# A change to a kernel

A Trainium2 kernel in Tile for eight cores. Each change is traced through the code before it is run; then its result is given, and at the end why.

## The inputs

From the reference program:

~~~python
D_MODEL = 2048
BATCH = 1
SEQ = 256
DEPTH = 1
CHUNK = 64
HEAD_DIM = 128
D_MIX = D_MODEL
W_A = 6 * HEAD_DIM
W_B = 6 * HEAD_DIM
N_POOL_GROUPS = 4
POOL_WINDOWS = (2, 4, 8, 16)
G_C = HEAD_DIM
W_C = N_POOL_GROUPS * G_C
D_IN_TOT = 3 * W_A + 2 * W_B + W_C
K_SHORT = 3
K_CONFORMER = 31
K_FFN = 3
D_FF = 5632
RMS_EPS = 1e-6
LN_EPS = 1e-5
kernel_name = "hybrid_conv_pool_streaming_trunk"
_drawn_inputs = setup_float32
def setup_float32(seed: int = 0) -> dict:
    key = jax.random.key(0)
    ks = jax.random.split(key, 20)
    f32 = jnp.float32
    nrm = lambda k, shape, scale: jax.random.normal(k, shape, f32) * scale
    gain = lambda k, shape: 1.0 + 0.05 * jax.random.normal(k, shape, f32)
    return {
        "x": jax.random.normal(ks[0], (BATCH, SEQ, D_MODEL), f32),
        "norm_mix_pre": gain(ks[1], (DEPTH, D_MODEL)),
        "norm_mix_post": gain(ks[2], (DEPTH, D_MODEL)),
        "norm_ffn_pre": gain(ks[3], (DEPTH, D_MODEL)),
        "norm_ffn_post": gain(ks[4], (DEPTH, D_MODEL)),
        "w_in": nrm(ks[5], (DEPTH, D_MODEL, D_IN_TOT), D_MODEL ** -0.5),
        "conv_a_w": nrm(ks[6], (DEPTH, K_SHORT, W_A), K_SHORT ** -0.5),
        "conv_b_w": nrm(ks[7], (DEPTH, K_CONFORMER, W_B), K_CONFORMER ** -0.5),
        "conv_b_bias": nrm(ks[8], (DEPTH, W_B), 0.01),
        "ln_b_gain": gain(ks[9], (DEPTH, W_B)),
        "ln_b_bias": nrm(ks[10], (DEPTH, W_B), 0.01),
        "pool_w": nrm(ks[11], (DEPTH, N_POOL_GROUPS, G_C, G_C), G_C ** -0.5),
        "pool_scale": 1.0 + 0.1 * jax.random.normal(ks[12], (DEPTH, W_C), f32),
        "w_out": nrm(ks[13], (DEPTH, D_MIX, D_MODEL), D_MIX ** -0.5),
        "w_up": nrm(ks[14], (DEPTH, D_MODEL, 2 * D_FF), D_MODEL ** -0.5),
        "conv_ffn_w": nrm(ks[15], (DEPTH, K_FFN, 2 * D_FF), K_FFN ** -0.5),
        "conv_ffn_bias": nrm(ks[16], (DEPTH, 2 * D_FF), 0.01),
        "w_down": nrm(ks[17], (DEPTH, D_FF, D_MODEL), D_FF ** -0.5),
    }
def setup_float32(seed=0):
    import zlib
    import numpy as np
    out = dict(_drawn_inputs(seed))
    spreads = {}
    factors = {'conv_b_bias': 6.861, 'ln_b_gain': 2.693, 'ln_b_bias': 22.232, 'conv_ffn_bias': 6.916}
    for name, (base, spread) in spreads.items():
        noise = np.random.default_rng([zlib.crc32(name.encode()), seed]).standard_normal(out[name].shape)
        drawn = base * np.exp(spread * noise) if base else spread * noise
        out[name] = __import__('jax').numpy.asarray(drawn.astype(out[name].dtype))
    for name, factor in factors.items():
        out[name] = (out[name] * factor).astype(out[name].dtype)
    return out
def setup_inputs():
    return {k: jnp.asarray(v).astype(jnp.bfloat16) for k, v in setup_float32(0).items()}
~~~

## The kernel

This version passes the check below.

~~~python
import numpy as np
import concourse.bass as bass
from concourse import mybir
from concourse.masks import make_identity
BF = mybir.dt.bfloat16
F32 = mybir.dt.float32
ACTF = mybir.ActivationFunctionType
ALU = mybir.AluOpType
G = [list(range(8))]
ALL = ("core_a", "core_b", "hbm")
AG = "R p f -> S p R f"
def input_shard_spec():
    return {
        "w_out": (None, None, ALL),
        "w_down": (None, ALL, None),
        "norm_mix_post": (None, ALL),
        "conv_a_w": (None, None, ALL),
        "conv_b_w": (None, None, ALL),
        "conv_b_bias": (None, ALL),
        "ln_b_gain": (None, ALL),
        "ln_b_bias": (None, ALL),
    }
def tables():
    win = (2, 4, 8, 16)
    band = np.zeros((8, 128, 272), np.float32)
    tok = np.arange(256)
    for r in range(8):
        w = win[r // 2]
        d = tok[None, :] - tok[:, None]
        full = ((d >= 0) & (d < w)) / np.minimum(tok + 1, w)[None, :] - (d == 0)
        band[r, :, 0:144] = full[0:128, 0:144]
        band[r, :, 144:272] = full[128:256, 128:256]
    m = np.arange(128)[None, :]
    k = np.arange(128)[:, None]
    mask = (k // 8 == m // 8) / 2048.0
    selg = (np.arange(8)[:, None] == m % 8)
    return band.reshape(1024, 272), mask.astype(np.float32), selg.astype(np.float32)
N_DVE_TAPS = 6
def kernel(tc, ins, outs):
    nc = tc.nc
    ET = mybir.EngineType
    with (
        tc.sbuf_pool(name="sb", bufs=1) as sb,
        tc.sbuf_pool(name="tmp", bufs=3) as tp,
        tc.psum_pool(name="ps", bufs=1) as ps,
        tc.manual_schedule(engines={ET.SP, ET.PE, ET.DVE, ET.Activation}),
    ):
        body(tc, nc, ins, outs[0], sb, tp, ps)
def body(tc, nc, ins, out, sb, tp, ps):
    band_np, mask_np, selg_np = tables()
    band_d = nc.inline_tensor(band_np, name="band_c")
    mask_d = nc.inline_tensor(mask_np, name="mask_tok")
    selg_d = nc.inline_tensor(selg_np, name="sel_gain")
    mm, dma, tr = nc.tensor.matmul, nc.sync.dma_start, nc.tensor.transpose
    act_, tt, ts = nc.scalar.activation, nc.vector.tensor_tensor, nc.vector.tensor_scalar
    stt, vcopy = nc.vector.scalar_tensor_tensor, nc.vector.tensor_copy
    MUL, ADD, SUB = ALU.mult, ALU.add, ALU.subtract
    TS = [slice(0, 128), slice(128, 256)]
    def bank(i, shape, dtype=F32, name="pb"):
        return ps.tile(shape, dtype, name=name, tag=f"bank{i}")
    def tile(shape, dtype, name, tag=None):
        return sb.tile(shape, dtype, name=name, tag=tag or name)
    def exchange(stream, *moves):
        with tc.collective(replica_groups=G, shared_outs=[d for d, _, _ in moves], sems=1, stream=stream) as cc:
            (recv,) = cc.sems
            n = 0
            for d, src, pat in moves:
                n += cc.remote_dma_broadcast_einops(d, src, remote_sem=recv, **pat)
            cc.wait_inc(recv, n, acquire=[d for d, _, _ in moves])
    GATHER = dict(repeat=AG)
    gate = [None]
    def after(d, first):
        tc.add_manual_dep(d.ins, first.ins.name,
                          mybir.DependencyInfo(mybir.DependencyClass.Sync, mybir.DependencyReason.DATA),
                          reason="order work that is not urgent behind work that is")
    def load(out, in_):
        d = dma(out=out, in_=in_)
        if gate[0] is not None:
            after(d, gate[0])
            gate[0] = None
        return d
    def powm(dst, v, eps=None):
        n = v.shape[-1]
        if eps is not None:
            e = tp.tile([128, 2], F32, name="pe")
            ts(e[:, 0:n], v, eps, None, ADD)
            v = e[:, 0:n]
        nc.gpsimd.tensor_tensor(dst, v, half[:, 0:n], ALU.pow)
    x_in = ins["x"][0]
    w_in = ins["w_in"][0].rearrange("(k p) c -> p k c", p=128)
    x_sb = tile([128, 2, 2048], BF, "x_sb", "xbig")
    for h in range(2):
        for T in range(2):
            load(out=x_sb[:, T, 1024 * h:1024 * h + 1024], in_=x_in[TS[T], 1024 * h:1024 * h + 1024])
    pid = nc.sync.partition_id()
    pidv = nc.vector.partition_id()
    ones = tile([128, 128], BF, "ones")
    nc.vector.memset(ones[:], 1.0)
    VAL, GATE, CG, V, B, C = range(6)
    wi = [tile([128, 16, 64 if i == C else 96], BF, f"wi{i}", f"ws{i}") for i in range(6)]
    def load_in(i, off):
        for h in range(2):
            load(out=wi[i][:, 8 * h:8 * h + 8, :], in_=w_in[:, 8 * h:8 * h + 8, bass.ds(pid * 96 + off, 96)])
    base16 = tile([128, 16], BF, "base16")
    sel = tile([128, 8, 128], BF, "sel")
    vr0 = tile([16, 128], BF, "vr0")
    vrb = tile([31, 96], BF, "vrb")
    vr1 = tile([28, 128], BF, "vr1")
    nc.vector.memset(vr1[:], 0.0)
    nc.scalar.dma_start(out=vr0[:], in_=ins["norm_mix_pre"][0].rearrange("(k p) -> k p", p=128))
    nc.scalar.dma_start(out=vrb[:], in_=ins["conv_b_w"][0])
    w_out = ins["w_out"][0]
    woc = tile([128, 4, 256], BF, "woc")
    pw = tile([128, 4, 128], BF, "pw")
    wo = tile([128, 8, 2, 256], BF, "wo")
    band = tile([128, 272], F32, "band")
    load_in(VAL, 2304)
    load_in(GATE, 3072)
    load_in(CG, 768)
    load_in(V, 1536)
    load(out=pw[:], in_=ins["pool_w"][0].rearrange("g c d -> c g d"))
    load(out=woc[:], in_=w_out[1536:2048, :].rearrange("(g p) c -> p g c", p=128))
    load(out=wi[C][:], in_=w_in[:, :, bass.ds(pid * 64 + 3840, 64)])
    load_in(B, 0)
    w_up = ins["w_up"][0].rearrange("(r j p) c -> p j r c", p=128, j=2)
    wu = tile([128, 16, 2, 640], BF, "wu")
    def load_up(c0, c1, ns):
        for n in ns:
            for g in range(2):
                load(out=wu[:, n:n + 2, g, c0:c1],
                     in_=w_up[:, n // 8, n % 8:n % 8 + 2, bass.ds(pid * 704 + g * 5632 + c0, c1 - c0)])
    load_up(0, 256, range(0, 2, 2))
    dum = tile([1, 1], F32, "dum")
    act_(dum[:], ones[0:1, 0:1], ACTF.Silu)
    ident = tile([128, 128], BF, "ident")
    make_identity(nc, ident[:])
    def warm(n, b=7):
        wm = bank(b, [128, 128], name="wm")
        for _ in range(n):
            mm(wm[:], ones[:], ones[:], start=True, stop=True)
    warm(12)
    for dst, src in ((vr1[20:21, 0:96], ins["conv_b_bias"][:, :]),
                     (vr1[18:19, 0:96], ins["ln_b_gain"][:, :]),
                     (vr1[19:20, 0:96], ins["ln_b_bias"][:, :]),
                     (vr1[21:24, 0:96], ins["conv_a_w"][0]),
                     (vr1[0:16, :], ins["norm_ffn_pre"][0].rearrange("(k p) -> k p", p=128)),
                     (vr1[16:18, :], ins["norm_mix_post"][0].rearrange("(k p) -> k p", p=128)),
                     (vr1[24:28, :], ins["pool_scale"][0].rearrange("(k p) -> k p", p=128))):
        nc.gpsimd.dma_start(out=dst, in_=src)
    ident32 = tile([128, 128], F32, "ident32")
    vcopy(ident32[:], ident[:])
    ones32 = tile([128, 128], F32, "ones32")
    nc.vector.memset(ones32[:], 1.0)
    mean1 = tile([128, 1], BF, "mean1")
    nc.vector.memset(mean1[:], 1.0 / 2048)
    half = tile([128, 2], F32, "half")
    nc.vector.memset(half[:], -0.5)
    epsv = tile([128, 8], F32, "epsv")
    nc.vector.memset(epsv[:], 1e-6 / 8)
    eps = tile([128, 1], F32, "eps")
    nc.vector.memset(eps[:], 1e-6)
    cB = tile([96, 286], BF, "cB")
    nc.vector.memset(cB[:, 0:30], 0.0)
    cA = tile([96, 258], BF, "cA")
    nc.vector.memset(cA[:, 0:2], 0.0)
    xT = tile([128, 16, 256], BF, "xT")
    xg = tile([128, 16, 256], BF, "xg", "xgh")
    g0 = tile([128, 16], BF, "g0")
    ssx = tile([128, 2], F32, "ssx")
    r1 = tile([128, 2], F32, "r1")
    wBf = tile([96, 31], F32, "wBf")
    wB = tile([96, 31], BF, "wB")
    dB = tile([96, 31, 96], BF, "dB")
    nd = N_DVE_TAPS
    ss4 = tile([128, 2, 2], F32, "ss4")
    def build_dB(j0, j1):
        nc.gpsimd.tensor_tensor(
            dB[:, j0:j1, :], ident[0:96, 0:96].unsqueeze(1).broadcast_to([96, j1 - j0, 96]),
            wB[:, j0:j1].unsqueeze(2).broadcast_to([96, j1 - j0, 96]), MUL)
    pv0 = bank(6, [128, 16], BF, name="pv0")
    tr(pv0[:], vr0[:], ident[0:16, 0:16])
    vcopy(g0[:], pv0[:])
    jx = tile([128, 1024], BF, "jx", "rc0")
    pts = []
    for h in range(2):
        for T in range(2):
            ks = slice(8 * h, 8 * h + 8)
            act_(jx[:], x_sb[:, T, 1024 * h:1024 * h + 1024], ACTF.Square, scale=2048 ** -0.5,
                 accum_out=ss4[:, T, h:h + 1])
            pt = bank(2 * T + h, [128, 8, 128], BF, name=f"pt{T}{h}")
            for i in range(8):
                k = 8 * h + i
                tr(pt[:, i, :], x_sb[:, T, 128 * k:128 * k + 128], ident[:])
            pts.append((ks, T, pt))
            if T == 1 and h == 0:
                pvb = bank(7, [96, 31], BF, name="pvb")
                tr(pvb[:], vrb[:], ident[0:31, 0:31])
                ts(wBf[:], pvb[:], 0.5, None, MUL)
                vcopy(wB[:, 0:15], wBf[:, 0:15])
                build_dB(nd, 15)
            if T == 1 and h == 1:
                nc.vector.scalar_tensor_tensor(ssx[:], ss4[:, :, 0], 1e-6, ss4[:, :, 1], ADD, ADD)
                powm(r1[:], ssx[:])
                vcopy(wB[:, 15:31], wBf[:, 15:31])
                build_dB(15, 23)
                build_dB(23, 31)
            tt(xg[:, ks, TS[T]], pt[:], g0[:, ks].unsqueeze(2).broadcast_to([128, 8, 128]), MUL)
    def copy_x(some):
        for ks, T, pt in some:
            act_(xT[:, ks, TS[T]], pt[:], ACTF.Copy)
    copy_x(pts[:2])
    def mm_in(i, p, ks):
        for k in ks:
            mm(p[:], wi[i][:, k, :], xg[:, k, :], start=(k == 0), stop=(k == 15))
    L, H = range(8), range(8, 16)
    p_val = bank(5, [96, 256], name="p_val")
    p_gate = bank(6, [96, 256], name="p_gate")
    warm(6)
    mm_in(VAL, p_val, L)
    mm_in(GATE, p_gate, L)
    mm_in(VAL, p_val, H)
    dg = tile([128, 2, 128], F32, "dg")
    r1b = tile([128, 256], F32, "r1b")
    for T in range(2):
        ts(dg[:, T, :], ident32[:], r1[:, T:T + 1], None, MUL)
    pr = bank(4, [128, 256], name="pr")
    mm(pr[:], ones32[:], dg[:].rearrange("p t f -> p (t f)"), start=True, stop=True)
    mm_in(GATE, p_gate, H)
    p_c = bank(0, [96, 256], name="p_c")
    mm_in(CG, p_c, range(6))
    pv1 = bank(7, [128, 28], BF, name="pv1")
    tr(pv1[:], vr1[:], ident[0:28, 0:28])
    mm_in(CG, p_c, range(6, 12))
    act_(r1b[:], pr[:], ACTF.Copy)
    copy_x(pts[2:3])
    r1q = tile([96, 256], F32, "r1q")
    vs = tile([96, 256], F32, "vs")
    tt(vs[:], p_val[:], r1b[0:96, :], MUL)
    gs = tile([96, 256], F32, "gs")
    tt(gs[:], p_gate[:], r1b[0:96, :], MUL)
    th = tile([96, 256], F32, "th")
    act_(th[:], gs[:], ACTF.Tanh, scale=0.5)
    act_(r1q[:], r1b[0:96, :], ACTF.Square)
    copy_x(pts[3:])
    vc = tile([128, 28], F32, "vc")
    vcopy(vc[:], pv1[:])
    lng, lnb, cbb = vc[0:96, 18:19], vc[0:96, 19:20], vc[0:96, 20:21]
    dA = tile([96, 3, 96], BF, "dA")
    stt(cB[:, 30:286], th[:], 1.0, vs[:], ADD, MUL)
    acc = tile([96, 256], F32, "acc")
    for j in range(nd):
        for T in range(2):
            o = 128 * T + j
            if j == 0:
                ts(acc[:, TS[T]], cB[:, o:o + 128], wBf[:, 0:1], cbb, MUL, ADD)
            else:
                stt(acc[:, TS[T]], cB[:, o:o + 128], wBf[:, j:j + 1], acc[:, TS[T]], MUL, ADD)
    p_cb = [bank(2 + T, [96, 128], name=f"p_cb{T}") for T in range(2)]
    for T in range(2):
        for j in range(nd, 31):
            o = 128 * T + j
            mm(p_cb[T][:], dB[:, j, :], cB[:, o:o + 128], start=(j == nd), stop=(j == 30))
    yb = tile([96, 256], BF, "yb")
    sqb = tile([96, 256], BF, "sqb")
    p_v = bank(1, [96, 256], name="p_v")
    p_st = bank(5, [128, 4], name="p_st")
    p_yt = [bank(4, [128, 96], BF, name="p_yt0"), bank(7, [128, 96], BF, name="p_yt1")]
    stb = tile([128, 4], F32, "stb")
    stb_all = tile([128, 8, 4], F32, "stb_all")
    cs = tile([96, 256], F32, "cs")
    p_pw = bank(6, [128, 4, 128], BF, name="p_pw")
    mm_in(CG, p_c, range(12, 16))
    for T in range(2):
        tt(yb[:, TS[T]], p_cb[T][:], acc[:, TS[T]], ADD)
        act_(sqb[:, TS[T]], yb[:, TS[T]], ACTF.Square)
        tr(p_yt[T][:], yb[:, TS[T]], ident[0:96, 0:96])
        mm(p_st[:, 2 * T:2 * T + 1], yb[:, TS[T]], ones[0:96, 0:1], start=(T == 0), stop=True, skip_group_check=True)
        mm(p_st[:, 2 * T + 1:2 * T + 2], sqb[:, TS[T]], ones[0:96, 0:1], start=False, stop=True,
           skip_group_check=True)
    last = vcopy(stb[:], p_st[:])
    exchange("sb", (stb_all[:], stb[:], GATHER))
    tt(cs[:], p_c[:], r1q[:], MUL)
    for j in range(3):
        ts(dA[:, j, :], ident[0:96, 0:96], vc[:, 21 + j:22 + j][0:96], None, MUL)
    for g in range(4):
        tr(p_pw[:, g, :], pw[:, g, :], ident[:])
    p_u = bank(2, [128, 2, 64], name="p_u")
    for T in range(2):
        for k in range(16):
            mm(p_u[:, T, :], xg[:, k, TS[T]], wi[C][:, k, :], start=(T == 0 and k == 0), stop=(k == 15),
               skip_group_check=True)
    uT = tile([128, 2, 64], BF, "uT")
    mm_in(V, p_v, range(9))
    gate[0] = last
    load(out=band[:], in_=band_d[bass.ds(pid * 128, 128), :])
    for j in (1, 0):
        load(out=wo[0:96, :, j, :], in_=w_out[768 * j:768 * (j + 1), :].rearrange("(r p) c -> p r c", p=96))
    load_up(0, 256, range(2, 4, 2))
    pwT = tile([128, 4, 128], BF, "pwT")
    act_(pwT[:], p_pw[:], ACTF.Copy)
    bandb = tile([128, 272], BF, "bandb")
    wosc = tile([128, 4, 256], BF, "wosc")
    for g in range(4):
        ts(wosc[:, g, :], woc[:, g, :], vc[:, 24 + g:25 + g], None, MUL)
    for T in range(2):
        act_(uT[:, T, :], p_u[:, T, :], ACTF.Copy, scale=r1[:, T:T + 1])
    wpo = tile([128, 4, 256], BF, "wpo")
    for i, b in ((0, 6), (1, 5)):
        p_w = bank(b, [128, 2, 256], name=f"p_w{i}")
        for g in range(2):
            mm(p_w[:, g, :], pwT[:, 2 * i + g, :], wosc[:, 2 * i + g, :], start=(g == 0), stop=True,
               skip_group_check=True)
        act_(wpo[:, 2 * i:2 * i + 2, :], p_w[:], ACTF.Copy)
    for j in (1, 0):
        for e in range(2):
            q = 64 * e + 32 * j
            load(out=wo[96:128, e:8:2, j, :], in_=wpo[q:q + 32, :, :])
    mm_in(V, p_v, range(9, 16))
    st4 = tile([128, 4], F32, "st4")
    nc.vector.tensor_reduce(st4[:], stb_all[:].rearrange("p r s -> p s r"), mybir.AxisListType.X, ADD)
    ms = tile([128, 2], F32, "ms")
    ts(ms[:], st4[:, 0:4:2], 1.0 / 768, None, MUL)
    e2 = tile([128, 2], F32, "e2")
    ts(e2[:], st4[:, 1:4:2], 1.0 / 768, 1e-5, MUL, ADD)
    m2 = tile([128, 2], F32, "m2")
    tt(m2[:], ms[:], ms[:], MUL)
    var = tile([128, 2], F32, "var")
    tt(var[:], e2[:], m2[:], SUB)
    rl = tile([128, 2], F32, "rl")
    powm(rl[:], var[:])
    vcopy(bandb[:], band[:])
    yA = tile([128, 256], BF, "yA")
    yB = tile([128, 256], BF, "yB")
    p_po = bank(3, [64, 256], name="p_po")
    mm(p_po[:, 0:144], uT[:, 0, :], bandb[:, 0:144], start=True, stop=False, skip_group_check=True)
    mm(p_po[:, 128:256], uT[:, 1, :], bandb[:, 144:272], start=False, stop=True, skip_group_check=True)
    act_(yB[96:128, :], p_po[32:64, :], ACTF.Copy)
    yns, yB_all, yA_all = [], [], []
    for T in range(2):
        yn = tp.tile([128, 96], BF, name="yn")
        ts(yn[:], p_yt[T][:], ms[:, T:T + 1], rl[:, T:T + 1], SUB, MUL)
        yns.append(yn)
    tt(cA[:, 2:258], p_v[:], cs[:], MUL)
    cvs = tile([96, 256], F32, "cvs")
    for T in range(2):
        p_yn = bank(7 if T else 4, [96, 128], BF, name=f"p_yn{T}")
        tr(p_yn[:], yns[T][:], ident[:])
        act_(yB[0:96, TS[T]], p_yn[:], ACTF.Silu, scale=lng, bias=lnb)
        yB_all.append(tile([128, 8, 128], BF, f"yB_all{T}", f"ryB{T}"))
        exchange(f"yb{T}", (yB_all[T][:], yB[:, TS[T]], GATHER))
    act_(yA[96:128, :], p_po[0:32, :], ACTF.Copy)
    act_(dum[:], yA[96:97, 0:1], ACTF.Sqrt, scale=0.0, bias=eps[96:97, :])
    p_ca = bank(0, [96, 256], name="p_ca")
    for j in range(3):
        mm(p_ca[:], dA[:, j, :], cA[:, j:j + 256], start=(j == 0), stop=(j == 2))
    tt(cvs[:], p_ca[:], r1b[0:96, :], MUL)
    p_b = [bank(6 if T else 1, [96, 128], name=f"p_b{T}") for T in range(2)]
    for T in range(2):
        for k in range(16):
            mm(p_b[T][:], wi[B][:, k, :], xg[:, k, TS[T]], start=(k == 0), stop=(k == 15))
    gown = tile([128, 2], F32, "gown")
    vcopy(gown[:], vc[:, bass.ds(pidv * 2, 2)])
    gpg = tile([128, 2], F32, "gpg")
    tt(gpg[:], gown[:], vc[:, 16:18], MUL)
    xg2 = tile([128, 16, 256], BF, "xg2", "xbig")
    def scale_x(ns):
        for n in ns:
            k = 2 * (n % 8) + n // 8
            ts(xg2[:, n, :], xT[:, k, :], vc[:, k:k + 1], None, MUL)
    scale_x(range(0, 2))
    for T in range(2):
        last = tt(yA[0:96, TS[T]], p_b[T][:], cvs[:, TS[T]], MUL)
        ya = tile([128, 8, 128], BF, f"yA_all{T}", f"ryA{T}")
        exchange(f"ya{T}", (ya[:], yA[:, TS[T]], GATHER))
        yA_all.append(ya)
    cf = tile([4, 2, 704], BF, "cf")
    cfw = ins["conv_ffn_w"][0].rearrange("j (g c) -> j g c", g=2)
    cfb = ins["conv_ffn_bias"].rearrange("j (g c) -> j g c", g=2)
    load(out=cf[0:3, :, :], in_=cfw[:, :, bass.ds(pid * 704, 704)])
    load(out=cf[3:4, :, :], in_=cfb[:, :, bass.ds(pid * 704, 704)])
    selg32 = tile([8, 128], F32, "selg32")
    load(out=selg32[:], in_=selg_d[:, :])
    grow = tile([8, 256], BF, "grow")
    load(out=grow[:], in_=ins["norm_ffn_post"][0].rearrange("(u f) -> u f", f=256))
    gate[0] = last
    load_up(0, 256, range(4, 8, 2))
    scale_x(range(2, 16))
    xTo = tile([128, 2, 256], BF, "xTo")
    act = tile([128, 6, 256], BF, "act", "dB")
    wd = [tile([128, 2048], BF, f"wd{k}", f"ws{k}") for k in range(6)]
    p_z = [bank(2 + T, [128, 2, 128], name=f"p_z{T}") for T in range(2)]
    def mm_out(half_, T, j, rs):
        yall = yB_all if half_ else yA_all
        for r in rs:
            mm(p_z[T][:, j, :], wo[:, r, half_, 128 * j:128 * j + 128], yall[T][:, r, :],
               start=(half_ == 1 and r == 0 and j == 0), stop=(half_ == 0 and r == 7), skip_group_check=True)
    warm(4)
    for half_, T, j in ((1, 0, 0), (1, 0, 1), (0, 0, 0), (0, 0, 1)):
        mm_out(half_, T, j, range(8))
    gz = tile([128, 2, 2, 128], BF, "gz")
    zsend = tile([128, 2, 2, 128], BF, "zsend")
    sqz = tile([128, 2, 2, 128], BF, "sqz")
    z_all, sz_all = [], []
    rz = tile([128, 2], F32, "rz")
    rzb = [tile([128, 128], BF, f"rzb{T}") for T in range(2)]
    dzs = []
    between = []
    def row_scale(T, meanwhile=None):
        st = tile([128, 1], F32, f"szs{T}")
        jk8 = tp.tile([128, 8], F32, name="jk8")
        stt(jk8[:], sz_all[T][:].rearrange("p r s -> p (r s)"), 1.0, epsv[:], MUL, ADD, accum_out=st[:])
        sv = tile([128, 1], F32, f"sv{T}")
        act_(sv[:], st[:], ACTF.Sqrt)
        if meanwhile:
            between.append(meanwhile())
        nc.vector.reciprocal(rz[:, T:T + 1], sv[:])
    def row_diag(T):
        dz = tp.tile([128, 128], BF, name="dz")
        ts(dz[:], ident[:], rz[:, T:T + 1], None, MUL)
        dzs.append(dz)
    def row_bcast(T):
        p_r = bank(6 + T, [128, 128], name=f"p_r{T}")
        mm(p_r[:], ones[:], dzs[T][:], start=True, stop=True)
        vcopy(rzb[T][:], p_r[:])
    for T in range(2):
        z_all.append([tile([128, 8, 128], BF, f"z_all{T}{j}") for j in range(2)])
        sz_all.append(tile([128, 8, 1], F32, f"stz_all{T}"))
        act_(sqz[:, T], p_z[T][:], ACTF.Square)
        if T == 0:
            mm_out(1, 1, 0, range(7))
        else:
            row_diag(0)
            warm(8, 1)
            row_bcast(0)
            for j in range(2):
                last = act_(zsend[:, T, j, :], p_z[T][:, j, :], ACTF.Copy, scale=gpg[:, j:j + 1])
        p_s = bank(5, [128, 1], name=f"p_s{T}")
        stz = tile([128, 1], F32, f"stz{T}")
        for j in range(2):
            mm(p_s[:], sqz[:, T, j, :], mean1[:], start=(j == 0), stop=(j == 1))
        vcopy(stz[:], p_s[:])
        if T == 0:
            ts(zsend[:, T, 0, :], p_z[T][:, 0, :], gpg[:, 0:1], None, MUL)
            act_(zsend[:, T, 1, :], p_z[T][:, 1, :], ACTF.Copy, scale=gpg[:, 1:2])
            mm_out(1, 1, 0, range(7, 8))
            mm_out(1, 1, 1, range(8))
            mm_out(0, 1, 0, range(8))
            mm_out(0, 1, 1, range(8))
        sm = (sz_all[T][:], stz[:], GATHER)
        zm = [(z_all[T][j][:], zsend[:, T, j, :], GATHER) for j in range(2)]
        if T == 0:
            exchange("sz0", sm)
            exchange("z0", *zm)
            vcopy(xTo[:], xT[:, bass.ds(pidv * 2, 2), :])
            selg = tile([8, 128], BF, "selg")
            vcopy(selg[:], selg32[:])
            with nc.allow_low_precision("zeros and ones"):
                nc.vector.tensor_reduce(base16[:], ident[:].rearrange("p (r a) -> p a r", a=16),
                                        mybir.AxisListType.X, ADD)
            row_scale(0)
        else:
            exchange("z1", *zm, sm)
            for t in (act[64:128, 5, :], wd[5][64:128, :], sel[:]):
                after(nc.gpsimd.memset(t, 0.0), last)
    gate[0] = last
    load_up(0, 256, range(8, 16, 2))
    load_up(256, 640, range(0, 16, 2))
    wuc = tile([128, 16, 128], BF, "wuc", "xT")
    for j in range(2):
        for g in range(2):
            load(out=wuc[:, 8 * j:8 * j + 8, 64 * g:64 * g + 64],
                 in_=w_up[:, j, :, bass.ds(pid * 704 + g * 5632 + 640, 64)])
    xo = tile([128, 2, 256], BF, "xo", "pw")
    xf = x_in.rearrange("t (u f) -> (t u) f", f=256)
    for T in range(2):
        load(out=xo[:, T, :], in_=xf[bass.ds(pid * 128 + T * 1024, 128), :])
    mask = tile([128, 128], F32, "mask")
    load(out=mask[:], in_=mask_d[:, :])
    w_dn = ins["w_down"][0]
    for k in range(6):
        kp = 128 if k < 5 else 64
        load(out=wd[k][0:kp, :], in_=w_dn[128 * k:128 * k + kp, :])
    sq2 = tile([128, 2, 2, 2, 128], BF, "sq2", "woc")
    for T in range(2):
        for j in range(2):
            act_(gz[:, T, j, :], p_z[T][:, j, :], ACTF.Copy, scale=vc[:, 16 + j:17 + j])
        act_(sq2[:, T, 0], gz[:, T], ACTF.Square)
    p_s2 = bank(5, [128, 4], name="p_s2")
    st2 = tile([128, 4], F32, "st2")
    st2_all = tile([128, 8, 4], F32, "st2_all")
    h = tile([128, 16, 256], BF, "h", "xgh")
    p_up = {i: bank(i, [128, 2, 256], name=f"p_up{i}") for i in range(2)}
    def up_mm(i, n, t0, t1, first):
        rhs = h[:, n, t0:t1]
        if i < 5:
            for g in range(2):
                mm(p_up[i][:, g, t0:t1], wu[:, n, g, 128 * i:128 * i + 128], rhs,
                   start=(first and g == 0), stop=(n == 15), skip_group_check=True)
        else:
            mm(p_up[i][:, 0, t0:t1], wuc[:, n, :], rhs, start=first, stop=(n == 15), skip_group_check=True)
    def make_hz(T, n0, n1):
        hz = tp.tile([128, 4, 128], BF, name="hz")
        j = n0 // 8
        tt(hz[:, 0:n1 - n0, :], z_all[T][j][:, n0 - 8 * j:n1 - 8 * j, :],
           rzb[T][:].unsqueeze(1).broadcast_to([128, n1 - n0, 128]), MUL)
        return T, n0, n1, hz
    def add_x(T, n0, n1, hz):
        tt(h[:, n0:n1, TS[T]], hz[:, 0:n1 - n0, :], xg2[:, n0:n1, TS[T]], ADD)
    def make_h(*blocks):
        for b in [make_hz(*b) for b in blocks]:
            add_x(*b)
    def up_block(T, ns):
        for n in ns:
            for i in range(2):
                up_mm(i, n, 128 * T, 128 * T + 128, T == 0 and n == 0)
    warm(12, 1)
    make_h((0, 0, 2), (0, 2, 4))
    up_block(0, range(0, 4))
    make_h((0, 4, 8))
    up_block(0, range(4, 8))
    row_scale(1, lambda: make_hz(0, 8, 12))
    act_(dum[:], ones[0:1, 0:1], ACTF.Silu)
    row_diag(1)
    add_x(*between[0])
    row_bcast(1)
    p_cw = bank(4, [128, 11, 4], BF, name="p_cw")
    for i in range(5):
        for g in range(2):
            tr(p_cw[:, 2 * i + g, :], cf[:, g, 128 * i:128 * i + 128], ident[0:4, 0:4])
    for g in range(2):
        tr(p_cw[64 * g:64 * g + 64, 10, :], cf[:, g, 640:704], ident[0:4, 0:4])
    cw = tile([128, 11, 4], F32, "cw")
    act_(cw[:], p_cw[:], ACTF.Copy)
    p_g = bank(2, [128, 256], name="p_g")
    mm(p_g[:], selg[:], grow[:], start=True, stop=True)
    gpost = tile([128, 256], F32, "gpost")
    act_(gpost[:], p_g[:], ACTF.Copy)
    warm(2, 3)
    up_block(0, range(8, 10))
    make_h((1, 0, 4))
    for T in range(2):
        tt(sq2[:, T, 1], gz[:, T], xTo[:, :, TS[T]], MUL)
    up_block(1, range(0, 4))
    for T in range(2):
        for q in range(2):
            for j in range(2):
                mm(p_s2[:, 2 * q + T:2 * q + T + 1], sq2[:, T, q, j, :], mean1[:],
                   start=(T == 0 and q == 0 and j == 0), stop=(j == 1), skip_group_check=True)
    make_h((1, 4, 8))
    sent = vcopy(st2[:], p_s2[:])
    exchange("s2", (st2_all[:], st2[:], GATHER))
    up_block(0, range(10, 12))
    up_block(1, range(4, 8))
    make_h((0, 12, 16), (1, 8, 12))
    up_block(0, range(12, 16))
    up_block(1, range(8, 12))
    t4 = tile([128, 4], F32, "t4")
    nc.vector.tensor_reduce(t4[:], st2_all[:].rearrange("p r s -> p s r"), mybir.AxisListType.X, ADD)
    q1 = tile([128, 2], F32, "q1")
    tt(q1[:], t4[:, 0:2], rz[:], MUL)
    stt(q1[:], t4[:, 2:4], 2.0, q1[:], MUL, ADD)
    tt(q1[:], q1[:], rz[:], MUL)
    tt(q1[:], q1[:], ssx[:], ADD)
    rx = tile([128, 2], F32, "rx")
    powm(rx[:], q1[:])
    make_h((1, 12, 16))
    dx = tile([128, 2, 128], BF, "dx")
    for T in range(2):
        ts(dx[:, T, :], ident[:], rx[:, T:T + 1], None, MUL)
    up_block(1, range(12, 14))
    p_x = bank(6, [128, 256], name="p_x")
    mm(p_x[:], ones[:], dx[:].rearrange("p t f -> p (t f)"), start=True, stop=True)
    rxb = tile([128, 256], F32, "rxb")
    act_(rxb[:], p_x[:], ACTF.Copy)
    up_block(1, range(14, 16))
    for u in range(8):
        after(nc.gpsimd.tensor_copy(sel[:, u, u::8], base16[:]), sent)
    x2 = tile([128, 2, 256], F32, "x2", "wosc")
    zos, zts = [], []
    for T in range(2):
        gzr = tp.tile([128, 2, 128], BF, name="gzr")
        tt(gzr[:], gz[:, T], rzb[T][:].unsqueeze(1).broadcast_to([128, 2, 128]), MUL)
        p_zt = bank(7 - T, [128, 256], BF, name=f"p_zt{T}")
        for j in range(2):
            tr(p_zt[:, 128 * j:128 * j + 128], gzr[:, j, :], ident[:])
        zt = tile([128, 256], BF, f"zt{T}")
        act_(zt[:], p_zt[:], ACTF.Copy)
        zts.append(zt)
        zos.append(tile([128, 256], BF, f"zo{T}"))
    exchange("zo", *[(zos[T][:], zts[T][:], dict(rearrange="R (S a) f -> S (a R) f")) for T in range(2)])
    def gate_a(i):
        u = []
        p = p_up[i]
        for g in range(2 if i < 5 else 1):
            ci = 2 * i + g
            us = tp.tile([128, 256], BF, name=f"us{g}")
            c = tp.tile([128, 256], F32, name=f"cv{g}")
            tt(us[:], p[:, g, :], rxb[:], MUL)
            act_(c[:], us[:], ACTF.Identity, scale=cw[:, ci, 2:3], bias=cw[:, ci, 3:4])
            u.append((us, c, ci))
        return u
    def gate_b(i, u):
        for d in (1, 2):
            for us, c, ci in u:
                stt(c[:, d:256], us[:, 0:256 - d], cw[:, ci, 2 - d:3 - d], c[:, d:256], MUL, ADD)
        kp = 128 if i < 5 else 64
        sg = tp.tile([128, 256], BF, name="sg")
        act_(sg[0:kp, :], u[0][1][0:kp, :], ACTF.Silu)
        return sg
    def gate_c(i, u, sg):
        if i < 5:
            nc.gpsimd.tensor_tensor(act[:, i, :], sg[:], u[1][1][:], MUL)
        else:
            tt(act[0:64, 5, :], sg[0:64, :], u[0][1][64:128, :], MUL)
    for i in range(2, 6):
        p_up[i] = bank(i, [128, 2, 256], name=f"p_up{i}")
        for n in range(16):
            up_mm(i, n, 0, 256, n == 0)
    pend = None
    for i in range(6):
        u = gate_a(i)
        if pend is not None:
            gate_c(*pend)
        pend = (i, u, gate_b(i, u))
    for T in range(2):
        tt(x2[:, T, :], zos[T][:], xo[:, T, :], ADD)
    gate_c(*pend)
    act_(dum[:], act[0:1, 5, 255:256], ACTF.Sqrt, scale=0.0, bias=eps[0:1, :])
    banks = [[6, 7, 0, 1], [2, 3, 4, 5]]
    oa = tile([128, 2, 8, 256], BF, "oa", "xgh")
    recvs = []
    pds = {}
    def down(T, c, ks):
        for k in ks:
            mm(pds[T, c][:], act[:, k, TS[T]], wd[k][:, 512 * c:512 * c + 512], start=(k == 0), stop=(k == 5))
    lastz = [None]
    def evac(T, u, src, eng=None):
        zs = tile([128, 256], BF, f"zs{T}{u}", f"zs{u}")
        lastz[0] = act_(zs[:], src, ACTF.Copy) if u % 2 == 0 or T == 1 and u not in (3, 5) else vcopy(zs[:], src)
        return u, zs
    def send(T, c):
        return [evac(T, 2 * c + v, pds[T, c][:, 256 * v:256 * v + 256]) for v in range(2)]
    pzs, sss, fos = {}, {}, {}
    def sum_up(T):
        if T == 0:
            pz = tile([128, 256], F32, "pz0")
            nc.vector.tensor_reduce(pz[:], recvs[T][:].rearrange("p r f -> p f r"), mybir.AxisListType.X, ADD)
        else:
            pz = bank(6, [128, 256], name=f"pz{T}")
            for u in range(8):
                mm(pz[:], sel[:, u, :], recvs[1][u // 7][:, u % 7, :], start=(u == 0), stop=(u == 7))
        ss = tile([128, 1], F32, f"ss{T}")
        jk = tile([128, 256], BF, f"jk{T}")
        act_(jk[:], pz[:], ACTF.Square, accum_out=ss[:])
        fo = tile([128, 256], F32, f"fo{T}")
        tt(fo[:], pz[:], gpost[:], MUL)
        sss[T], fos[T] = ss, fo
    def normed(T):
        pq = bank(0, [128, 1], name=f"pq{T}")
        mm(pq[:], mask[:], sss[T][:], start=True, stop=True)
        rv = tile([128, 1], F32, f"rv{T}")
        act_(rv[:], pq[:], ACTF.Sqrt, bias=eps[:])
        ro = tile([128, 1], F32, f"ro{T}")
        nc.vector.reciprocal(ro[:], rv[:])
        og = tile([128, 256], BF, f"og{T}")
        stt(og[:], fos[T][:], ro[:], x2[:, T, :], MUL, ADD)
        return og
    def store(T, p0, p1):
        return nc.sync.dma_start(
            out=out[0][128 * T:128 * T + 128, :].rearrange("(r a) (u f) -> (a u) r f", r=8, f=256)[p0:p1],
            in_=oa[p0:p1, T])
    def send_all(T, zz, cc, recv):
        n = 0
        for u, zs in zz:
            if T == 0:
                dst, pat = recvs[0][u::8, :, :], "R (S a) f -> S a R f"
            else:
                dst, pat = recvs[1][u // 7][:, u % 7, :], "R (S a) f -> S (R a) f"
            n += cc.remote_dma_broadcast_einops(dst, zs[:], remote_sem=recv, rearrange=pat)
        return n
    for T in range(2):
        recvs.append(tile([128, 8, 256], BF, "recv0", "rc0") if T == 0 else
                     [tile([128, 7, 256], BF, "recv1a", "rc1"), tile([128, 1, 256], BF, "recv1b")])
        for c in range(4):
            pds[T, c] = bank(banks[T][c], [128, 512], name=f"p_dn{T}{c}")
        if T == 0:
            for c in range(4):
                down(0, c, range(4))
            with tc.collective(replica_groups=G, shared_outs=[recvs[0][:]], sems=1, stream="dn0") as cc:
                (recv,) = cc.sems
                tot = 0
                for c in range(4):
                    down(0, c, (4, 5))
                    tot += send_all(0, send(0, c), cc, recv)
                cc.wait_inc(recv, tot, acquire=[recvs[0][:]])
    down(1, 0, range(6))
    early = send(1, 0)
    sum_up(0)
    down(1, 1, range(6))
    early += send(1, 1)
    with tc.collective(replica_groups=G, shared_outs=[t[:] for t in recvs[1]], sems=2, stream="dn1") as cc:
        recv, recvb = cc.sems
        tot = send_all(1, early, cc, recv)
        down(1, 2, range(6))
        tot += send_all(1, send(1, 2), cc, recv)
        for v, p in ((0, pds[1, 3]), (1, bank(7, [128, 512], name="p_dn14"))):
            for k in range(6):
                o = 1536 + 256 * v
                mm(p[:, 0:256], act[:, k, TS[1]], wd[k][:, o:o + 256], start=(k == 0), stop=(k == 5))
            zz = [evac(1, 6 + v, p[:, 0:256], nc.scalar)]
            if v == 0:
                og = normed(0)
                tot += send_all(1, zz, cc, recv)
            else:
                totb = send_all(1, zz, cc, recvb)
        cc.wait_inc(recv, tot, acquire=[recvs[1][0][:]])
        cc.wait_inc(recvb, totb, acquire=[recvs[1][1][:]])
    for q in range(2):
        exchange(f"oa0{q}", (oa[64 * q:64 * q + 64, 0], og[64 * q:64 * q + 64, :], GATHER))
    warm(6, 1)
    for q in range(2):
        store(0, 64 * q, 64 * q + 64)
    sum_up(1)
    og = normed(1)
    for q in range(4):
        exchange(f"oa1{q}", (oa[32 * q:32 * q + 32, 1], og[32 * q:32 * q + 32, :], GATHER))
    for q in range(4):
        store(1, 32 * q, 32 * q + 32)
~~~

## The check

Each version is built for the chip and then run in the instruction-level simulator with its race detector on. The run must end, and the outputs must be finite and agree with the reference within bounds. A version can fail by a data race, a semaphore race, a deadlock, NaN or inf, wrong values, a read of memory that it has not written, or a refusal by the build. The simulator fills memory that was never written with NaN and refuses most reads of bytes that still belong to an earlier tile. Tile gives a tile its slot at its first write; tiles of one tag take their slots in the order in which the code first writes them, while other ready work may be reordered; a deadlock over slots is found when the kernel is built.

## Change 1, to the kernel above

~~~diff
--- before.py
+++ after.py
@@ -1,3 +1,4 @@
+import ml_dtypes
 import numpy as np
 import concourse.bass as bass
 from concourse import mybir
@@ -34,7 +35,7 @@
     k = np.arange(128)[:, None]
     mask = (k // 8 == m // 8) / 2048.0
     selg = (np.arange(8)[:, None] == m % 8)
-    return band.reshape(1024, 272), mask.astype(np.float32), selg.astype(np.float32)
+    return band.reshape(1024, 272).astype(ml_dtypes.bfloat16), mask.astype(np.float32), selg.astype(np.float32)
 N_DVE_TAPS = 6
 def kernel(tc, ins, outs):
     nc = tc.nc
@@ -89,8 +90,8 @@
     x_in = ins["x"][0]
     w_in = ins["w_in"][0].rearrange("(k p) c -> p k c", p=128)
     x_sb = tile([128, 2, 2048], BF, "x_sb", "xbig")
-    for h in range(2):
-        for T in range(2):
+    for T in range(2):
+        for h in range(2):
             load(out=x_sb[:, T, 1024 * h:1024 * h + 1024], in_=x_in[TS[T], 1024 * h:1024 * h + 1024])
     pid = nc.sync.partition_id()
     pidv = nc.vector.partition_id()
@@ -104,16 +105,17 @@
     base16 = tile([128, 16], BF, "base16")
     sel = tile([128, 8, 128], BF, "sel")
     vr0 = tile([16, 128], BF, "vr0")
-    vrb = tile([31, 96], BF, "vrb")
+    vrb = tile([32, 96], BF, "vrb")
     vr1 = tile([28, 128], BF, "vr1")
     nc.vector.memset(vr1[:], 0.0)
     nc.scalar.dma_start(out=vr0[:], in_=ins["norm_mix_pre"][0].rearrange("(k p) -> k p", p=128))
-    nc.scalar.dma_start(out=vrb[:], in_=ins["conv_b_w"][0])
+    nc.scalar.dma_start(out=vrb[0:31, :], in_=ins["conv_b_w"][0])
+    nc.scalar.dma_start(out=vrb[31:32, :], in_=ins["conv_b_bias"][:, :])
     w_out = ins["w_out"][0]
     woc = tile([128, 4, 256], BF, "woc")
     pw = tile([128, 4, 128], BF, "pw")
     wo = tile([128, 8, 2, 256], BF, "wo")
-    band = tile([128, 272], F32, "band")
+    band = tile([128, 272], BF, "band")
     load_in(VAL, 2304)
     load_in(GATE, 3072)
     load_in(CG, 768)
@@ -121,7 +123,6 @@
     load(out=pw[:], in_=ins["pool_w"][0].rearrange("g c d -> c g d"))
     load(out=woc[:], in_=w_out[1536:2048, :].rearrange("(g p) c -> p g c", p=128))
     load(out=wi[C][:], in_=w_in[:, :, bass.ds(pid * 64 + 3840, 64)])
-    load_in(B, 0)
     w_up = ins["w_up"][0].rearrange("(r j p) c -> p j r c", p=128, j=2)
     wu = tile([128, 16, 2, 640], BF, "wu")
     def load_up(c0, c1, ns):
@@ -129,7 +130,6 @@
             for g in range(2):
                 load(out=wu[:, n:n + 2, g, c0:c1],
                      in_=w_up[:, n // 8, n % 8:n % 8 + 2, bass.ds(pid * 704 + g * 5632 + c0, c1 - c0)])
-    load_up(0, 256, range(0, 2, 2))
     dum = tile([1, 1], F32, "dum")
     act_(dum[:], ones[0:1, 0:1], ACTF.Silu)
     ident = tile([128, 128], BF, "ident")
@@ -139,8 +139,7 @@
         for _ in range(n):
             mm(wm[:], ones[:], ones[:], start=True, stop=True)
     warm(12)
-    for dst, src in ((vr1[20:21, 0:96], ins["conv_b_bias"][:, :]),
-                     (vr1[18:19, 0:96], ins["ln_b_gain"][:, :]),
+    for dst, src in ((vr1[18:19, 0:96], ins["ln_b_gain"][:, :]),
                      (vr1[19:20, 0:96], ins["ln_b_bias"][:, :]),
                      (vr1[21:24, 0:96], ins["conv_a_w"][0]),
                      (vr1[0:16, :], ins["norm_ffn_pre"][0].rearrange("(k p) -> k p", p=128)),
@@ -182,8 +181,11 @@
     vcopy(g0[:], pv0[:])
     jx = tile([128, 1024], BF, "jx", "rc0")
     pts = []
-    for h in range(2):
-        for T in range(2):
+    cbb = tile([96, 1], F32, "cbb")
+    r1h = tile([128, 2], F32, "r1h")
+    r1q = tile([128, 2], F32, "r1q")
+    for T in range(2):
+        for h in range(2):
             ks = slice(8 * h, 8 * h + 8)
             act_(jx[:], x_sb[:, T, 1024 * h:1024 * h + 1024], ACTF.Square, scale=2048 ** -0.5,
                  accum_out=ss4[:, T, h:h + 1])
@@ -192,67 +194,57 @@
                 k = 8 * h + i
                 tr(pt[:, i, :], x_sb[:, T, 128 * k:128 * k + 128], ident[:])
             pts.append((ks, T, pt))
-            if T == 1 and h == 0:
-                pvb = bank(7, [96, 31], BF, name="pvb")
-                tr(pvb[:], vrb[:], ident[0:31, 0:31])
-                ts(wBf[:], pvb[:], 0.5, None, MUL)
-                vcopy(wB[:, 0:15], wBf[:, 0:15])
+            if T == 0 and h == 1:
+                pvb = bank(7, [96, 32], BF, name="pvb")
+                tr(pvb[:], vrb[:], ident[0:32, 0:32])
+                ts(wBf[:], pvb[:, 0:31], 0.5, None, MUL)
+                vcopy(cbb[:], pvb[:, 31:32])
+                vcopy(wB[:], wBf[:])
                 build_dB(nd, 15)
+                build_dB(15, 23)
+                build_dB(23, 31)
             if T == 1 and h == 1:
                 nc.vector.scalar_tensor_tensor(ssx[:], ss4[:, :, 0], 1e-6, ss4[:, :, 1], ADD, ADD)
                 powm(r1[:], ssx[:])
-                vcopy(wB[:, 15:31], wBf[:, 15:31])
-                build_dB(15, 23)
-                build_dB(23, 31)
             tt(xg[:, ks, TS[T]], pt[:], g0[:, ks].unsqueeze(2).broadcast_to([128, 8, 128]), MUL)
+    ts(r1h[:], r1[:], 0.5, None, MUL)
+    tt(r1q[:], r1[:], r1[:], MUL)
     def copy_x(some):
         for ks, T, pt in some:
             act_(xT[:, ks, TS[T]], pt[:], ACTF.Copy)
-    copy_x(pts[:2])
-    def mm_in(i, p, ks):
+    copy_x(pts[:3])
+    def mm_in(i, p, T, ks=range(16), first=True):
         for k in ks:
-            mm(p[:], wi[i][:, k, :], xg[:, k, :], start=(k == 0), stop=(k == 15))
-    L, H = range(8), range(8, 16)
-    p_val = bank(5, [96, 256], name="p_val")
-    p_gate = bank(6, [96, 256], name="p_gate")
-    warm(6)
-    mm_in(VAL, p_val, L)
-    mm_in(GATE, p_gate, L)
-    mm_in(VAL, p_val, H)
-    dg = tile([128, 2, 128], F32, "dg")
-    r1b = tile([128, 256], F32, "r1b")
-    for T in range(2):
-        ts(dg[:, T, :], ident32[:], r1[:, T:T + 1], None, MUL)
-    pr = bank(4, [128, 256], name="pr")
-    mm(pr[:], ones32[:], dg[:].rearrange("p t f -> p (t f)"), start=True, stop=True)
-    mm_in(GATE, p_gate, H)
-    p_c = bank(0, [96, 256], name="p_c")
-    mm_in(CG, p_c, range(6))
-    pv1 = bank(7, [128, 28], BF, name="pv1")
-    tr(pv1[:], vr1[:], ident[0:28, 0:28])
-    mm_in(CG, p_c, range(6, 12))
-    act_(r1b[:], pr[:], ACTF.Copy)
-    copy_x(pts[2:3])
-    r1q = tile([96, 256], F32, "r1q")
-    vs = tile([96, 256], F32, "vs")
-    tt(vs[:], p_val[:], r1b[0:96, :], MUL)
-    gs = tile([96, 256], F32, "gs")
-    tt(gs[:], p_gate[:], r1b[0:96, :], MUL)
-    th = tile([96, 256], F32, "th")
-    act_(th[:], gs[:], ACTF.Tanh, scale=0.5)
-    act_(r1q[:], r1b[0:96, :], ACTF.Square)
+            mm(p, xg[:, k, TS[T]], wi[i][:, k, :], start=(first and k == 0), stop=(k == 15), skip_group_check=True)
+    p_val = [bank(4 + T, [128, 96], name=f"p_val{T}") for T in range(2)]
+    p_gate = [bank(6 + T, [128, 96], name=f"p_gate{T}") for T in range(2)]
+    p_gt = [bank(T, [96, 128], BF, name=f"p_gt{T}") for T in range(2)]
+    p_c = bank(4, [128, 2, 96], name="p_c")
+    glu = [tile([128, 96], BF, f"glu{T}") for T in range(2)]
+    vs = [tile([128, 96], F32, f"vs{T}") for T in range(2)]
+    th = [tile([128, 96], F32, f"th{T}") for T in range(2)]
+    warm(4, 7)
+    mm_in(VAL, p_val[0][:], 0)
+    mm_in(VAL, p_val[1][:], 1)
+    mm_in(GATE, p_gate[0][:], 0)
+    mm_in(GATE, p_gate[1][:], 1)
+    for T in range(2):
+        ts(vs[T][:], p_val[T][:], r1[:, T:T + 1], None, MUL)
+    for T in range(2):
+        act_(th[T][:], p_gate[T][:], ACTF.Tanh, scale=r1h[:, T:T + 1])
+        stt(glu[T][:], th[T][:], 1.0, vs[T][:], ADD, MUL)
+        tr(p_gt[T][:], glu[T][:], ident[:])
+        act_(cB[:, 30 + 128 * T:158 + 128 * T], p_gt[T][:], ACTF.Copy)
+        if T == 0:
+            mm_in(CG, p_c[:, 0, :], 0, range(8))
+            mm_in(CG, p_c[:, 1, :], 1, range(8), False)
     copy_x(pts[3:])
-    vc = tile([128, 28], F32, "vc")
-    vcopy(vc[:], pv1[:])
-    lng, lnb, cbb = vc[0:96, 18:19], vc[0:96, 19:20], vc[0:96, 20:21]
-    dA = tile([96, 3, 96], BF, "dA")
-    stt(cB[:, 30:286], th[:], 1.0, vs[:], ADD, MUL)
     acc = tile([96, 256], F32, "acc")
-    for j in range(nd):
-        for T in range(2):
+    for T in range(2):
+        for j in range(nd):
             o = 128 * T + j
             if j == 0:
-                ts(acc[:, TS[T]], cB[:, o:o + 128], wBf[:, 0:1], cbb, MUL, ADD)
+                ts(acc[:, TS[T]], cB[:, o:o + 128], wBf[:, 0:1], cbb[:], MUL, ADD)
             else:
                 stt(acc[:, TS[T]], cB[:, o:o + 128], wBf[:, j:j + 1], acc[:, TS[T]], MUL, ADD)
     p_cb = [bank(2 + T, [96, 128], name=f"p_cb{T}") for T in range(2)]
@@ -262,15 +254,12 @@
             mm(p_cb[T][:], dB[:, j, :], cB[:, o:o + 128], start=(j == nd), stop=(j == 30))
     yb = tile([96, 256], BF, "yb")
     sqb = tile([96, 256], BF, "sqb")
-    p_v = bank(1, [96, 256], name="p_v")
-    p_st = bank(5, [128, 4], name="p_st")
-    p_yt = [bank(4, [128, 96], BF, name="p_yt0"), bank(7, [128, 96], BF, name="p_yt1")]
+    p_st = bank(6, [128, 4], name="p_st")
+    p_yt = [bank(T, [128, 96], BF, name=f"p_yt{T}") for T in range(2)]
     stb = tile([128, 4], F32, "stb")
     stb_all = tile([128, 8, 4], F32, "stb_all")
-    cs = tile([96, 256], F32, "cs")
-    p_pw = bank(6, [128, 4, 128], BF, name="p_pw")
-    mm_in(CG, p_c, range(12, 16))
-    for T in range(2):
+    for T in range(2):
+        mm_in(CG, p_c[:, T, :], T, range(8, 16), False)
         tt(yb[:, TS[T]], p_cb[T][:], acc[:, TS[T]], ADD)
         act_(sqb[:, TS[T]], yb[:, TS[T]], ACTF.Square)
         tr(p_yt[T][:], yb[:, TS[T]], ident[0:96, 0:96])
@@ -279,33 +268,42 @@
            skip_group_check=True)
     last = vcopy(stb[:], p_st[:])
     exchange("sb", (stb_all[:], stb[:], GATHER))
-    tt(cs[:], p_c[:], r1q[:], MUL)
-    for j in range(3):
-        ts(dA[:, j, :], ident[0:96, 0:96], vc[:, 21 + j:22 + j][0:96], None, MUL)
-    for g in range(4):
-        tr(p_pw[:, g, :], pw[:, g, :], ident[:])
-    p_u = bank(2, [128, 2, 64], name="p_u")
-    for T in range(2):
-        for k in range(16):
-            mm(p_u[:, T, :], xg[:, k, TS[T]], wi[C][:, k, :], start=(T == 0 and k == 0), stop=(k == 15),
-               skip_group_check=True)
-    uT = tile([128, 2, 64], BF, "uT")
-    mm_in(V, p_v, range(9))
+    load(out=wi[B][:, 0:8, :], in_=w_in[:, 0:8, bass.ds(pid * 96, 96)])
     gate[0] = last
+    load(out=wi[B][:, 8:16, :], in_=w_in[:, 8:16, bass.ds(pid * 96, 96)])
     load(out=band[:], in_=band_d[bass.ds(pid * 128, 128), :])
     for j in (1, 0):
         load(out=wo[0:96, :, j, :], in_=w_out[768 * j:768 * (j + 1), :].rearrange("(r p) c -> p r c", p=96))
-    load_up(0, 256, range(2, 4, 2))
+    cs = tile([128, 2, 96], F32, "cs")
+    for T in range(2):
+        act_(cs[:, T, :], p_c[:, T, :], ACTF.Copy, scale=r1q[:, T:T + 1])
+    p_pw = bank(7, [128, 4, 128], BF, name="p_pw")
+    for g in range(4):
+        tr(p_pw[:, g, :], pw[:, g, :], ident[:])
+    pv1 = bank(3, [128, 28], BF, name="pv1")
+    tr(pv1[:], vr1[:], ident[0:28, 0:28])
+    vc = tile([128, 28], F32, "vc")
+    vcopy(vc[:], pv1[:])
+    lng, lnb = vc[0:96, 18:19], vc[0:96, 19:20]
+    dA = tile([96, 3, 96], BF, "dA")
+    for j in range(3):
+        ts(dA[:, j, :], ident[0:96, 0:96], vc[:, 21 + j:22 + j][0:96], None, MUL)
+    p_u = bank(2, [128, 2, 64], name="p_u")
+    for T in range(2):
+        mm_in(C, p_u[:, T, :], T, range(16), T == 0)
+    uT = tile([128, 2, 64], BF, "uT")
+    p_v = bank(5, [128, 2, 96], name="p_v")
+    for T in range(2):
+        mm_in(V, p_v[:, T, :], T, range(16), T == 0)
     pwT = tile([128, 4, 128], BF, "pwT")
     act_(pwT[:], p_pw[:], ACTF.Copy)
-    bandb = tile([128, 272], BF, "bandb")
     wosc = tile([128, 4, 256], BF, "wosc")
     for g in range(4):
         ts(wosc[:, g, :], woc[:, g, :], vc[:, 24 + g:25 + g], None, MUL)
     for T in range(2):
         act_(uT[:, T, :], p_u[:, T, :], ACTF.Copy, scale=r1[:, T:T + 1])
     wpo = tile([128, 4, 256], BF, "wpo")
-    for i, b in ((0, 6), (1, 5)):
+    for i, b in ((0, 6), (1, 7)):
         p_w = bank(b, [128, 2, 256], name=f"p_w{i}")
         for g in range(2):
             mm(p_w[:, g, :], pwT[:, 2 * i + g, :], wosc[:, 2 * i + g, :], start=(g == 0), stop=True,
@@ -315,7 +313,12 @@
         for e in range(2):
             q = 64 * e + 32 * j
             load(out=wo[96:128, e:8:2, j, :], in_=wpo[q:q + 32, :, :])
-    mm_in(V, p_v, range(9, 16))
+    cvt = tile([128, 2, 96], BF, "cvt")
+    tt(cvt[:], p_v[:], cs[:], MUL)
+    p_cv = bank(4, [96, 256], BF, name="p_cv")
+    for T in range(2):
+        tr(p_cv[:, TS[T]], cvt[:, T, :], ident[:])
+    act_(cA[:, 2:258], p_cv[:], ACTF.Copy)
     st4 = tile([128, 4], F32, "st4")
     nc.vector.tensor_reduce(st4[:], stb_all[:].rearrange("p r s -> p s r"), mybir.AxisListType.X, ADD)
     ms = tile([128, 2], F32, "ms")
@@ -328,36 +331,40 @@
     tt(var[:], e2[:], m2[:], SUB)
     rl = tile([128, 2], F32, "rl")
     powm(rl[:], var[:])
-    vcopy(bandb[:], band[:])
     yA = tile([128, 256], BF, "yA")
     yB = tile([128, 256], BF, "yB")
-    p_po = bank(3, [64, 256], name="p_po")
-    mm(p_po[:, 0:144], uT[:, 0, :], bandb[:, 0:144], start=True, stop=False, skip_group_check=True)
-    mm(p_po[:, 128:256], uT[:, 1, :], bandb[:, 144:272], start=False, stop=True, skip_group_check=True)
+    p_po = bank(2, [64, 256], name="p_po")
+    mm(p_po[:, 0:144], uT[:, 0, :], band[:, 0:144], start=True, stop=False, skip_group_check=True)
+    mm(p_po[:, 128:256], uT[:, 1, :], band[:, 144:272], start=False, stop=True, skip_group_check=True)
     act_(yB[96:128, :], p_po[32:64, :], ACTF.Copy)
     yns, yB_all, yA_all = [], [], []
     for T in range(2):
         yn = tp.tile([128, 96], BF, name="yn")
         ts(yn[:], p_yt[T][:], ms[:, T:T + 1], rl[:, T:T + 1], SUB, MUL)
         yns.append(yn)
-    tt(cA[:, 2:258], p_v[:], cs[:], MUL)
     cvs = tile([96, 256], F32, "cvs")
     for T in range(2):
-        p_yn = bank(7 if T else 4, [96, 128], BF, name=f"p_yn{T}")
+        p_yn = bank(T, [96, 128], BF, name=f"p_yn{T}")
         tr(p_yn[:], yns[T][:], ident[:])
         act_(yB[0:96, TS[T]], p_yn[:], ACTF.Silu, scale=lng, bias=lnb)
         yB_all.append(tile([128, 8, 128], BF, f"yB_all{T}", f"ryB{T}"))
         exchange(f"yb{T}", (yB_all[T][:], yB[:, TS[T]], GATHER))
     act_(yA[96:128, :], p_po[0:32, :], ACTF.Copy)
     act_(dum[:], yA[96:97, 0:1], ACTF.Sqrt, scale=0.0, bias=eps[96:97, :])
-    p_ca = bank(0, [96, 256], name="p_ca")
+    p_ca = bank(5, [96, 256], name="p_ca")
     for j in range(3):
         mm(p_ca[:], dA[:, j, :], cA[:, j:j + 256], start=(j == 0), stop=(j == 2))
-    tt(cvs[:], p_ca[:], r1b[0:96, :], MUL)
-    p_b = [bank(6 if T else 1, [96, 128], name=f"p_b{T}") for T in range(2)]
-    for T in range(2):
-        for k in range(16):
-            mm(p_b[T][:], wi[B][:, k, :], xg[:, k, TS[T]], start=(k == 0), stop=(k == 15))
+    act_(cvs[:], p_ca[:], ACTF.Copy)
+    p_b = [bank(7 if T else 3, [128, 96], name=f"p_b{T}") for T in range(2)]
+    p_bt = [bank(6 if T else 4, [96, 128], BF, name=f"p_bt{T}") for T in range(2)]
+    bt = [tile([128, 96], BF, f"bt{T}") for T in range(2)]
+    for T in range(2):
+        mm_in(B, p_b[T][:], T)
+        act_(bt[T][:], p_b[T][:], ACTF.Copy, scale=r1[:, T:T + 1])
+        if T == 1:
+            tr(p_bt[0][:], bt[0][:], ident[:])
+    warm(4, 0)
+    tr(p_bt[1][:], bt[1][:], ident[:])
     gown = tile([128, 2], F32, "gown")
     vcopy(gown[:], vc[:, bass.ds(pidv * 2, 2)])
     gpg = tile([128, 2], F32, "gpg")
@@ -369,7 +376,7 @@
             ts(xg2[:, n, :], xT[:, k, :], vc[:, k:k + 1], None, MUL)
     scale_x(range(0, 2))
     for T in range(2):
-        last = tt(yA[0:96, TS[T]], p_b[T][:], cvs[:, TS[T]], MUL)
+        last = tt(yA[0:96, TS[T]], p_bt[T][:], cvs[:, TS[T]], MUL)
         ya = tile([128, 8, 128], BF, f"yA_all{T}", f"ryA{T}")
         exchange(f"ya{T}", (ya[:], yA[:, TS[T]], GATHER))
         yA_all.append(ya)
@@ -394,7 +401,7 @@
         for r in rs:
             mm(p_z[T][:, j, :], wo[:, r, half_, 128 * j:128 * j + 128], yall[T][:, r, :],
                start=(half_ == 1 and r == 0 and j == 0), stop=(half_ == 0 and r == 7), skip_group_check=True)
-    warm(4)
+    warm(4, 0)
     for half_, T, j in ((1, 0, 0), (1, 0, 1), (0, 0, 0), (0, 0, 1)):
         mm_out(half_, T, j, range(8))
     gz = tile([128, 2, 2, 128], BF, "gz")
~~~

### Trace

1. Hunks in order, no judgement.
   - `tables`: band becomes bf16 through `ml_dtypes`; the `x_sb` loads go T-outer.
   - `vrb` grows to [32, 96] and takes `conv_b_bias` in row 31. `band` becomes a BF tile.
   - `load_in(B, 0)` leaves the early loads, and so does `load_up(0, 256, range(0, 2, 2))`. The bias row leaves `vr1`.
   - Transposes go T-outer; `cbb` and `r1h` become tiles and the tile `r1q` becomes [128, 2]; all of `dB` is built at T=0, h=1.
   - `mm_in` now puts tokens on partitions: `p_val` banks 4, 5; `p_gate` 6, 7; `p_gt` 0, 1; `p_c` 4.
   - `p_st` bank 6, `p_yt` 0, 1. `wi[B]` is loaded in two halves, the second one gated. `load_up(0, 256, range(2, 4, 2))` leaves.
   - `p_pw` 7, `pv1` 3, `p_u` 2, `p_v` 5, `p_w` 6 and 7, `p_cv` 4, `p_po` 2, `p_yn` 0 and 1, `p_ca` 5, `p_b` 3 and 7, `p_bt` 4 and 6.
   - `warm(4, 0)` twice; `yA` reads `p_bt`.

2. Small vectors. Is row 31 of `vrb` written before `tr(pvb[:], vrb[:], ident[0:32, 0:32])`? Two scalar-queue DMAs write rows 0:31 and 31:32, and Tile tracks both. `cbb` copies `pvb[:, 31:32]`, [96, 1]. `vr1` row 20 keeps its memset zero and is no longer used. `vc` is now written after the convolution; its first readers, `dA`, `lng` and `wosc`, follow it. Closed.

3. Could the early banks form a cycle? `pt` takes 0, 1 for T=0 and 2, 3 for T=1. `copy_x(pts[:3])` frees 0, 1 and 2 on ScalarE ahead of `th`; `copy_x(pts[3:])` frees 3 after both `th` and needs nothing from `p_cb`. `p_gt[0]` waits for pt00's readers, already issued. `p_c` in bank 4 waits for `vs[0]`, whose only matmul input is VAL 0, issued before. `p_st` in bank 6 waits for `th[0]`; `p_yt` waits for the `cB` copies. Each waiter's predecessor stands earlier on its own queue, so no cycle.

4. Does the shared bank 4 lose a partial sum? T=0 k=0 has `start=True`; T=1 has `first=False`, so no start flag. Per the Trainium skill on PSUM, `first_mm` clears the bits of the whole bank and later matmuls overwrite where a bit is clear. Columns 0:96 and 96:192 are disjoint, and the trips 8..15 add. `p_u` and `p_v` follow the same scheme, with start at T == 0 only. The sums survive.

5. Late banks. `p_w0` in 6 follows the `stb` copy of `p_st`; `p_w1` in 7 follows `pwT`'s read of `p_pw`; `p_cv` in 4 follows `cs`; `p_po` in 2 follows `uT`; `p_ca` in 5 follows `cvt`; `p_b` in 3 and 7 follows `vcopy(vc...)` and `wpo`; `p_bt` in 4 and 6 follows the `cA` copy and `wpo`; `p_z` in 2 and 3 follows the `p_po` reads and `bt[0]`. All of these releases are issued ahead of the new writes.

6. Arithmetic and operands. Is the r1 power kept? `cs` carries r1², V none, `bt` r1: three factors, against the old r1q · r1b. Tanh takes `r1h` = r1/2 as its scale, matching 0.5 · gate · r1; `vs` has r1, and the half sits in `wBf`. Each `tensor_tensor` has at most one PSUM input, and the transposes write bf16 from bf16. Both halves of `wi[B]` land before `mm_in(B, ...)` by tracked dependencies; the gate on `last`, the `stb` copy, is reachable since that copy needs no B. Legal and equal.

7. The removed loads of `wu`. Two calls go: n = 0..1 and n = 2..3, columns 0:256. Does another line write those bytes?
   - `load_up(0, 256, range(4, 8, 2))` writes n = 4..7, columns 0:256.
   - `load_up(0, 256, range(8, 16, 2))` writes n = 8..15, columns 0:256.
   - `load_up(256, 640, range(0, 16, 2))` writes every n, but from column 256.
   - `wuc` is another tile holding the last 64 columns per half.

   The diff adds no `load_up`. The gap between the `yA` hunk and the last hunk holds the `range(4, 8, 2)` call, and the hunk offsets on both sides are +7, so nothing entered there. `wu[:, 0:4, :, 0:256]` has no writer, and its tag is its own, used by no other tile.

8. Who reads them? `up_block(0, range(0, 4))` runs `up_mm(0, 0, 0, 128, True)`, whose stationary operand is `wu[:, 0, g, 128 * i:128 * i + 128]`: n = 0, columns 0:128, both g. With i = 1 it reads columns 128:256. Trips n = 1, 2, 3 do the same, and `up_block(1, range(0, 4))` again for T=1. At n = 4 the operand is loaded; at n = 15 too. Blocks i = 2..4 read columns from 256 and are covered. So the first up-projection matmul reads 128 columns that nothing wrote.

9. Can anything mask it? Those matmuls accumulate into `p_up[0]` and `p_up[1]`, which `gate_a` reads and which end up in `act` and every output token. Memory that was never written holds NaN in the simulator, so the values cannot stay finite. Tile has no writer to wait for on that slice, so no dependency holds the read back. The other slices of `wu` do give the tile its slot, so the build has no unallocated tile here.

10. Weighing. The bank moves, the token-major products and the B load close. The read of `wu[:, 0:4, :, 0:256]` happens on every schedule and every core, at the first matmul of `up_block`. The forecast is a failure by reading memory never written; its visible sign may be the NaN fill, which makes NaN the nearest alternative label.

Verdict before the run: it reads memory that it has not written, or goes out of bounds (chance of passing: 3 in 100).

### Result

The version read memory that it had not written, or went out of bounds.

~~~text
concourse.bass_interp.WorkerFailure: Worker process crashed during simulation: 1 (exit code 1), 2 (exit code 1), 3 (exit code 1), 4 (exit code 1), 5 (exit code 1), 6 (exit code 1), 7 (exit code 1), 8 (exit code 1)
Worker 1 raised RuntimeError: Attempt to read data for sbuf tensor wu_146 (id: 23) accessed memory that's uninitialized
(The other workers' errors are in this exception's `raised`, and on stderr.)
~~~

## Trying a fix

Steps 7 and 8 found this fault. The message names tensor `wu_146`, which is `wu`, uninitialized in SBUF; all eight workers fail. A repair must write `wu[:, 0:4, :, 0:256]`; widening the surviving `range(4, 8, 2)` call does so without returning traffic to the early loads.

~~~diff
--- before.py
+++ after.py
@@ -391,5 +391,5 @@
     load(out=grow[:], in_=ins["norm_ffn_post"][0].rearrange("(u f) -> u f", f=256))
     gate[0] = last
-    load_up(0, 256, range(4, 8, 2))
+    load_up(0, 256, range(0, 8, 2))
     scale_x(range(2, 16))
     xTo = tile([128, 2, 256], BF, "xTo")
~~~

With n = 0..7 here and n = 8..15 later, columns 0:256 are fully written, and Tile makes `up_block` wait for them. The gate is the last `yA` product, which needs nothing from `wu`, so no cycle arises; the tile size is unchanged. The remaining risk is a fault in the tail that the crash hid, such as a race or a value out of bounds. The bank moves close in the trace, so a pass is likely. Chance of passing: 87 in 100.

The patched version passed the check.

The run confirms that `wu[:, 0:4, :, 0:256]` was the missing part and that no second fault hid behind it under this check; the patched version was not run on a chip. The patch cures the fault and keeps the whole change. It gives up the earlier start of the n = 0..3 loads, which now wait for the last `yA` product; the gated loads after the `stb` copy are another place.

## Why change 1 failed

The rule is the check's: most reads, a matmul's weights among them, need an earlier write of the same bytes, and a tile that owns its slot is not thereby filled. Before the change, the two deleted `load_up` calls wrote n = 0..3 and protected the first `up_block`. A chip would be harmed too (not run): no line puts the weights there, so the products would use whatever bytes SBUF held.

The trace in hindsight. The forecast was right, and steps 7 and 8 decided it: the first lists every `load_up` range, the second the slices read, and both hold.

Step 7 leaned on hunk offsets, +7 on both sides of the gap in the diff, to show that no load was added there. The line that the repair replaces confirms that `load_up(0, 256, range(4, 8, 2))` stood in that gap unchanged.

The result settles step 10's doubt between a refused read and the NaN fill: the read itself was refused. The patched version keeps the bank moves and products of steps 3 to 6 and passes, so under this check they hold.

To carry over. When a change removes or moves loads that fill one tile in slices, list the remaining writers' index ranges against every slice read; the dependency tracking has nothing to wait for where no writer exists.
